# A change to a kernel

A Trainium2 kernel in Tile. Each change is traced through the code before it is run; then its result is given, and at the end why.

## The inputs

From the reference program:

~~~python
D_MODEL = 1024
BATCH = 1
SEQ = 1024
DEPTH = 1
DEC_BATCH = 8
DEC_SEQ = 4
PAST_LEN = 8192
PAGE_SIZE = 128
POOL_WINDOWS = (2, 4, 8, 16)
POOL_GROUPS = len(POOL_WINDOWS)
POOL_WIDTH = D_MODEL
POOL_GROUP_DIM = POOL_WIDTH // POOL_GROUPS
POOL_HIST = max(POOL_WINDOWS) - 1
MLSTM_WIDTH = 2 * D_MODEL
N_HEADS = 4
HEAD_DIM = MLSTM_WIDTH // N_HEADS
CONV_W = 4
PLE_DIM = 256
CHUNK = 128
EPS = 1e-6
F_BIAS_LO = 3.0
F_BIAS_HI = 6.0
SPLIT_SIZES = (POOL_WIDTH, POOL_WIDTH, 2 * MLSTM_WIDTH, MLSTM_WIDTH, MLSTM_WIDTH, MLSTM_WIDTH, 2 * N_HEADS, 2 * D_MODEL)
N_IN = sum(SPLIT_SIZES)
SPLIT_OFFSETS = tuple(int(v) for v in np.cumsum(SPLIT_SIZES)[:-1])
kernel_name = 'hybrid_pool_mlstm_decode_step'
_drawn_inputs = setup_inputs
def setup_inputs(seed: int = 0) -> dict:
    key = jax.random.key(seed)
    ks = jax.random.split(key, 32)
    def nrm(k, shape, s):
        return jax.random.normal(k, shape, jnp.float32) * s
    f_bias = jnp.linspace(F_BIAS_LO, F_BIAS_HI, N_HEADS, dtype=jnp.float32)[None, :] + nrm(ks[21], (DEPTH, N_HEADS), 0.1)
    i_bias = nrm(ks[22], (DEPTH, N_HEADS), 0.1)
    return {
        'x_prompt': nrm(ks[0], (BATCH, SEQ, D_MODEL), 1.0),
        'x_sample': nrm(ks[1], (DEC_BATCH, DEC_SEQ, D_MODEL), 1.0),
        'state_pool': nrm(ks[2], (DEPTH, DEC_BATCH, POOL_HIST, POOL_WIDTH), 1.0),
        'state_conv': nrm(ks[3], (DEPTH, DEC_BATCH, CONV_W - 1, 2 * MLSTM_WIDTH), 1.0),
        'state_mlstm_C': nrm(ks[4], (DEPTH, DEC_BATCH, N_HEADS, HEAD_DIM, HEAD_DIM), HEAD_DIM ** -0.5),
        'state_mlstm_n': nrm(ks[5], (DEPTH, DEC_BATCH, N_HEADS, HEAD_DIM), 0.1),
        'state_mlstm_m': nrm(ks[6], (DEPTH, DEC_BATCH, N_HEADS), 1.0),
        'p_prompt': nrm(ks[7], (DEPTH, BATCH, SEQ, PLE_DIM), 1.0),
        'p_sample': nrm(ks[8], (DEPTH, DEC_BATCH, DEC_SEQ, PLE_DIM), 1.0),
        'norm_w': 1.0 + nrm(ks[9], (DEPTH, D_MODEL), 0.05),
        'w_in': nrm(ks[10], (DEPTH, D_MODEL, N_IN), D_MODEL ** -0.5),
        'b_if': jnp.concatenate([i_bias, f_bias], axis=-1),
        'conv_w': nrm(ks[11], (DEPTH, CONV_W, 2 * MLSTM_WIDTH), CONV_W ** -0.5),
        'conv_b': nrm(ks[12], (DEPTH, 2 * MLSTM_WIDTH), 0.01),
        'pool_w': nrm(ks[13], (DEPTH, POOL_GROUPS, POOL_GROUP_DIM, POOL_GROUP_DIM), POOL_GROUP_DIM ** -0.5),
        'pool_scale': 1.0 + nrm(ks[14], (DEPTH, POOL_WIDTH), 0.05),
        'w_pool_down': nrm(ks[15], (DEPTH, POOL_WIDTH, D_MODEL), POOL_WIDTH ** -0.5),
        'mlstm_norm_w': 1.0 + nrm(ks[16], (DEPTH, MLSTM_WIDTH), 0.05),
        'w_mlstm_down': nrm(ks[17], (DEPTH, MLSTM_WIDTH, D_MODEL), MLSTM_WIDTH ** -0.5),
        'w_out': nrm(ks[18], (DEPTH, D_MODEL, D_MODEL), D_MODEL ** -0.5),
        'w_ple': nrm(ks[19], (DEPTH, PLE_DIM, D_MODEL), PLE_DIM ** -0.5),
        'ple_norm_w': 1.0 + nrm(ks[20], (DEPTH, D_MODEL), 0.05),
        'w_ple_gate': nrm(ks[23], (DEPTH, D_MODEL, D_MODEL), D_MODEL ** -0.5),
        'final_norm_w': 1.0 + nrm(ks[24], (D_MODEL,), 0.05),
    }
def setup_inputs(seed=0):
    import zlib
    import numpy as np
    out = dict(_drawn_inputs(seed))
    spreads = {}
    factors = {'conv_b': 2.695, 'pool_scale': 4.746, 'mlstm_norm_w': 4.308, 'ple_norm_w': 27.224}
    for name, (base, spread) in spreads.items():
        noise = np.random.default_rng([zlib.crc32(name.encode()), seed]).standard_normal(out[name].shape)
        drawn = base * np.exp(spread * noise) if base else spread * noise
        out[name] = __import__('jax').numpy.asarray(drawn.astype(out[name].dtype))
    for name, factor in factors.items():
        out[name] = (out[name] * factor).astype(out[name].dtype)
    return out
~~~

## The kernel

This version passes the check below. Parts that the changes do not touch are left out, as marked.

~~~python
from contextlib import ExitStack
import numpy as np
import concourse.bacc as bacc
import concourse.bass as bass
import concourse.tile as tile
from concourse import bass_utils, mybir
from concourse.masks import make_identity
F32 = mybir.dt.float32
F32R = mybir.dt.float32r
AF = mybir.ActivationFunctionType
ALU = mybir.AluOpType
AX = mybir.AxisListType
PSUM = bass.MemoryType.PSUM
DRAM = bass.MemoryType.DRAM
P = 128
D = 1024
T = 1024
DB, DS = 8, 4
NS = DB * DS
NT = T + NS
H, DH = 4, 512
M = H * DH
KT = D // P
L = 128
NCH = T // L
CW = NT // 3
# ... lines 27 to 29 left out
PH = 15
PLE = 256
KSC = float(DH) ** -0.5
O_PIN, O_PZ, O_Q, O_K = 0, D, 2 * D, 2 * D + M
O_V = 2 * D + 2 * M
O_O = O_V + M
O_Z = O_O + M
O_IF = O_Z + M
# ... lines 38 to 43 stand in the diff
        self.n = 0
        self.bg = None
    def pool(self, name, side="left"):
        st = ExitStack()
        kw = dict(reuse_waits="tile")
        p = st.enter_context(self.tc.tile_pool(name=name, bufs=1, side=side, **kw))
        return p, st
    def t(self, pool, shape, tag, dt=F32, bufs=1):
        self.n += 1
        return pool.tile(list(shape), dt, name=f"{tag}_{self.n}", tag=tag, bufs=bufs)
    def mmps(self):
        return self.t(self.ps, [P, 512], "mm", bufs=self.nmm)
    def miscps(self):
        return self.t(self.ps, [P, 512], "misc", bufs=self.nmisc)
    def hi(self, out, in_, scale=None):
        if scale is None:
            self.nc.scalar.activation(out, in_, AF.Copy)
        else:
            self.nc.scalar.activation(out, in_, AF.Identity, scale=scale)
    def lo(self, out, in_, hi, scale=None):
        if scale is None:
            self.nc.vector.tensor_tensor(out=out, in0=in_, in1=hi.bitcast(F32), op=ALU.subtract)
        else:
            self.nc.vector.scalar_tensor_tensor(out=out, in0=in_, scalar=scale, in1=hi.bitcast(F32),
                                                op0=ALU.mult, op1=ALU.subtract)
    def mm3(self, ps, sh, sl, mh, ml, start, stop):
        mm = self.nc.tensor.matmul
        mm(ps, lhsT=sh, rhs=mh, start=start, stop=False)
        mm(ps, lhsT=sh, rhs=ml, start=False, stop=False)
        mm(ps, lhsT=sl, rhs=mh, start=False, stop=stop)
    def rstd(self, pool, ss, n, rows=P):
        nc = self.nc
        ms = self.t(pool, [P, 1], "rs_ms", bufs=3)
        nc.vector.tensor_scalar(out=ms[:rows], in0=ss, scalar1=1.0 / n, scalar2=EPS, op0=ALU.mult, op1=ALU.add)
        r = self.t(pool, [P, 1], "rs_r", bufs=3)
        nc.gpsimd.tensor_tensor(out=r[:rows], in0=ms[:rows], in1=self.mhalf[:rows], op=ALU.pow)
        return r[:rows]
    def load_w(self, ap, n, scale=None):
        nc = self.nc
        kt = ap.shape[0] // P
        out = []
        for k0 in range(0, kt, 4):
            kk = min(4, kt - k0)
            raw = self.t(self.wp, [P, 4, 256], "wraw", bufs=2)
            nc.sync.dma_start(raw[:, :kk, :n], ap[k0 * P:(k0 + kk) * P].rearrange("(k p) n -> p k n", p=P))
            hi = self.t(self.wp, [P, 4, 256], "whi", F32R, bufs=3)
            lo = self.t(self.wp, [P, 4, 256], "wlo", F32R, bufs=3)
            if scale is None:
                self.hi(hi[:, :kk, :n], raw[:, :kk, :n])
                self.lo(lo[:, :kk, :n], raw[:, :kk, :n], hi[:, :kk, :n])
            else:
                for k in range(kk):
                    s = scale[:, k0 + k:k0 + k + 1]
# ... lines 97 to 110 stand in the diff
                         k == 0, k == kt - 1)
            consume(j, ps)
        if kt == KT:
            self.tick()
    def feed(self, gen, rate):
        self.bg, self.rate, self.acc = gen, rate, 0.0
    def tick(self):
        if self.bg is None:
            return
        self.acc += self.rate
        while self.acc >= 1.0 and self.bg is not None:
            self.acc -= 1.0
            if next(self.bg, None) is None:
                self.bg = None
    def drain(self):
        while self.bg is not None:
            if next(self.bg, None) is None:
                self.bg = None
    def consts(self):
        nc, I = self.nc, self.I
        c = self.cp
        self.ident = self.t(c, [P, P], "ident")
        make_identity(nc, self.ident)
        self.mhalf = self.t(c, [P, 1], "mhalf")
# ... lines 135 to 158 stand in the diff
        nc.gpsimd.affine_select(out=tri, in_=one, pattern=[[1, P]], compare_op=ALU.is_ge, fill=0.0, base=0,
                                channel_multiplier=-1)
        self.cmask = self.t(c, [P, P], "cmask")
        nc.vector.tensor_scalar(out=self.cmask, in0=tri, scalar1=-1.0, scalar2=-NEG, op0=ALU.add, op1=ALU.mult)
        self.bcol = self.t(c, [P, DB], "bcol")
        self.smask = self.t(c, [P, NS], "smask")
        for g in range(4):
            s = slice(32 * g, 32 * g + 32)
            nc.vector.tensor_reduce(out=self.bcol[s, :], in_=self.ident[s, s].rearrange("p (b j) -> p b j", j=DS),
                                    axis=AX.X, op=ALU.add)
            nc.vector.tensor_tensor(out=self.smask[s, :].rearrange("p (b j) -> p b j", j=DS),
                                    in0=tri[s, s].rearrange("p (b j) -> p b j", j=DS),
                                    in1=self.bcol[s, :].unsqueeze(2).to_broadcast([32, DB, DS]), op=ALU.mult)
        nc.vector.tensor_scalar(out=self.smask, in0=self.smask, scalar1=-1.0, scalar2=-NEG, op0=ALU.add, op1=ALU.mult)
        self.brow = self.t(c, [P, DB, NS], "brow")
        nc.gpsimd.memset(self.brow, 0.0)
        for b in range(DB):
            nc.gpsimd.memset(self.brow[:, b, b * DS:(b + 1) * DS], 1.0)
        self.sel = self.t(c, [P, NS], "sel")
        nc.vector.tensor_reduce(out=self.sel, in_=self.ident.rearrange("p (g t) -> p t g", g=4), axis=AX.X,
                                op=ALU.add)
        cnt = self.t(self.ap_, [P, 16], "cnt")
        nc.gpsimd.iota(cnt, pattern=[[1, 16]], base=1, channel_multiplier=0, allow_small_or_imprecise_dtypes=True)
        self.icnt = self.t(c, [P, 16], "icnt")
        nc.vector.reciprocal(self.icnt, cnt)
        self.chist = self.t(c, [P, 32, 24], "chist")
        h1 = self.t(self.ap_, [24, 2 * M], "h1")
        nc.sync.dma_start(h1, I["state_conv"].rearrange("b j f -> (b j) f"))
        for f0 in range(0, 32, 16):
            ps = self.mmps()
            for f in range(16):
# ... lines 190 to 220 stand in the diff
                for a, (x, rows) in enumerate(xs):
                    nc.tensor.transpose(ps[:, a * P:a * P + rows], x[:rows, k * P:(k + 1) * P],
                                        self.ident[:rows, :rows])
                s = slice(i0 * P, i0 * P + w)
# ... lines 225 to 246 stand in the diff
        R, W = H * NCH, L + DS
        gi = self.t(a, [R, W], "gi")
        gf = self.t(a, [R, W], "gf")
        bif = self.t(a, [R, 2], "bif")
        m0 = self.t(a, [R, 1], "m0")
        for x, t_ in ((0, gi), (1, gf)):
            src = gD[4 * x:4 * x + 4]
            nc.sync.dma_start(t_[:, :L], src[:, :T].rearrange("h (c l) -> h c l", l=L))
            nc.sync.dma_start(t_[:, L:], src[:, T:].rearrange("h (b t) -> h b t", t=DS))
            nc.sync.dma_start(bif[:, x:x + 1], I["b_if"][4 * x:4 * x + 4].unsqueeze(1).to_broadcast([4, NCH]))
        nc.sync.dma_start(m0, I["state_mlstm_m"].rearrange("b h -> h b"), allow_slow_non_contiguous=True)
        nc.vector.tensor_scalar(out=gi, in0=gi, scalar1=bif[:, 0:1], scalar2=None, op0=ALU.add)
        nc.vector.tensor_scalar(out=gf, in0=gf, scalar1=bif[:, 1:2], scalar2=None, op0=ALU.add)
        ab = self.t(a, [R, W], "gab")
        nc.vector.scalar_tensor_tensor(out=ab, in0=gf, scalar=-1.0, in1=gf, op0=ALU.mult, op1=ALU.max)
# ... lines 262 to 267 left out
        on = self.t(a, [R, W], "gon")
        nc.vector.memset(on, 1.0)
        for s in (slice(0, L), slice(L, W)):
            nc.vector.tensor_tensor_scan(out=b[:, s], data0=on[:, s], data1=lf[:, s], initial=0.0, op0=ALU.mult,
                                         op1=ALU.add)
        nc.vector.tensor_tensor_scan(out=m[:, :L], data0=lf[:, :L], data1=gi[:, :L], initial=BIG, op0=ALU.add,
                                     op1=ALU.max)
        nc.vector.tensor_tensor_scan(out=m[:, L:], data0=lf[:, L:], data1=gi[:, L:], initial=m0, op0=ALU.add,
# ... lines 276 to 278 left out
        nc.sync.dma_start(endD[0].unsqueeze(1), b[:, L - 1:L])
        nc.sync.dma_start(endD[1].unsqueeze(1), m[:, L - 1:L])
# ... lines 281 to 293 left out
        bm = self.t(a, [R, W], "gbm")
# ... lines 295 to 319 left out
        ps = self.miscps()
# ... lines 321 to 356 left out
    def qk_tile(self, w, f, ft, q_not_k):
# ... lines 358 to 363 left out
        def ev(j, ps):
# ... lines 365 to 372 left out
            if j == 2:
# ... lines 374 to 378 left out
                nc.gpsimd.tensor_copy(self.nc27[:, ft, 3:27].rearrange("p (b t) -> p b t", t=3), zs[:, :, 4:7])
            prev[0] = z
            acc = self.t(g, [P, 376], "acc", bufs=2)
            nc.scalar.activation(acc[:, :tot], z[:, 3:3 + tot], AF.Identity, scale=wc(3), bias=self.cb[:, ft:ft + 1])
            for o in range(3):
                nc.vector.scalar_tensor_tensor(out=acc[:, :tot], in0=z[:, o:o + tot], scalar=wc(o), in1=acc[:, :tot],
                                               op0=ALU.mult, op1=ALU.add)
            sg = self.t(g, [P, 376], "sg", bufs=2)
            nc.scalar.activation(sg[:, :tot], acc[:, :tot], AF.Sigmoid)
            ksc = 1.0 if q_not_k else KSC
            nc.vector.scalar_tensor_tensor(out=out[:, j * CW:j * CW + n], in0=acc[:, :n], scalar=ksc, in1=sg[:, :n],
                                           op0=ALU.mult, op1=ALU.mult)
            if j == 2:
                dst = (self.qs if q_not_k else self.ks)[:, h * 4 + dt, :].rearrange("p (b t) -> p b t", t=DS)
                v = lambda x: x[:, 320:376].rearrange("p (b t) -> p b t", t=7)[:, :, 3:7]
                nc.vector.scalar_tensor_tensor(out=dst, in0=v(acc), scalar=ksc, in1=v(sg), op0=ALU.mult, op1=ALU.mult)
                nc.sync.dma_start(self.qkD[h][:, (0 if q_not_k else 4) + dt, :], out)
        self.fm(w, f, self.hmov, ev)
    def new_conv(self, h, q_not_k):
        nc, O = self.nc, self.O
        f0 = (0 if q_not_k else 16) + h * 4
        ps = self.mmps()
        for f in range(4):
            nc.tensor.transpose(ps[:27, f * P:(f + 1) * P], self.nc27[:, f0 + f, :], self.ident)
        st = self.t(self.gp, [P, 512], "tst", bufs=3)[:27]
        nc.scalar.activation(st, ps[:27, :], AF.Copy)
        s = slice(f0 * P, (f0 + 4) * P)
        nc.sync.dma_start(O["new_conv_prompt"][:, s], st[0:3, :])
        nc.sync.dma_start(O["new_conv_sample"][:, :, s].rearrange("b t f -> (b t) f"), st[3:27, :])
    def tok_group(self, w, kind, h, c0):
        nc = self.nc
        g = self.gp
        def act(st, ps, shape_ps):
            if kind == "v":
                nc.scalar.activation(st, ps, AF.Copy)
            elif kind == "o":
                nc.scalar.activation(st, ps, AF.Sigmoid)
            else:
# ... lines 417 to 422 stand in the diff
                for k in range(KT):
                    s = slice((i + a) * P, (i + a + 1) * P)
                    self.mm3(ps[:, a * 256:(a + 1) * 256], self.hh[:, k, s], self.hl[:, k, s], w[k][0], w[k][1],
                             k == 0, k == KT - 1)
            st = self.t(g, [P, 512], "tst", bufs=3)
            act(st, ps, 512)
            nc.sync.dma_start(dst[i * P:(i + 2) * P, c0:c0 + 256].rearrange("(a p) n -> p a n", p=P),
# ... lines 430 to 459 stand in the diff
                w = self.load_w(I["w_in"][:, off + h * DH + g * 256:off + h * DH + (g + 1) * 256], 256)
                self.tok_group(w, kind, h, g * 256)
    def attn_setup(self):
        nc = self.nc
        a = self.atp
        self.vhi = [self.t(a, [P, 2, 258], f"vhi{i}", F32R) for i in range(1)]
        self.vlo = [self.t(a, [P, 2, 258], f"vlo{i}", F32R) for i in range(1)]
# ... lines 467 to 474 left out
    def attn_step(self, h, c):
        nc, O = self.nc, self.O
        a = self.atp
        s = slice(c * L, (c + 1) * L)
        qk = self.t(a, [P, 8, L], "qk", bufs=2)
# ... lines 480 to 482 left out
        dg = self.t(a, [P, 2, L], "dg", bufs=2)
# ... lines 484 to 491 left out
        v3 = v.rearrange("p (a n) -> p a n", a=2)
        self.hi(vh[:, :, 0:256], v3)
        self.lo(vl[:, :, 0:256], v3, vh[:, :, 0:256])
        r = h * NCH + c
        w_s, emn = self.tok[:, 1, r:r + 1], self.tok[:, 2, r:r + 1]
        ps = self.miscps()
        for d in range(4):
# ... lines 499 to 506 stand in the diff
        cut = lambda x: ((num[:, 0, :258], x[:, 0, :]), (num[:, 1, :256], x[:, 1, :256]))
        for (o_, mh), (_, ml) in zip(cut(vh), cut(vl)):
            self.mm3(o_, ph, pl, mh, ml, True, c == 0)
        if c:
            qg = self.t(a, [P, 4, L], "t2k", bufs=3)
            nc.vector.tensor_tensor(out=qg, in0=qk[:, 0:4, :], in1=dg[:, 1:2, :].to_broadcast([P, 4, L]), op=ALU.mult)
            qh = self.t(a, [P, 4, L], "qh", F32R, bufs=1)
            ql = self.t(a, [P, 4, L], "ql", F32R, bufs=1)
            self.hi(qh, qg)
            self.lo(ql, qg, qh)
            for d in range(4):
                for (o_, mh), (_, ml) in zip(cut(self.Ch[:, d]), cut(self.Cl[:, d])):
                    self.mm3(o_, qh[:, d], ql[:, d], mh, ml, False, d == 3)
        ps = self.miscps()
        for d in range(4):
            nc.tensor.transpose(ps[:, d * P:(d + 1) * P], qk[:, 4 + d, :], self.ident)
# ... lines 523 to 525 left out
        self.hi(kh, ps3, w_s)
        self.lo(kl, ps3, kh, w_s)
        for d in range(4):
            for x, n in ((0, 258), (1, 256)):
                kv = self.t(self.ps, [P, 512], "kv", bufs=2)
                self.mm3(kv[:, :n], kh[:, d], kl[:, d], vh[:, x, :n], vl[:, x, :n], True, True)
                if c == 0:
                    nc.vector.tensor_copy(self.C[:, d, x, :n], kv[:, :n])
                else:
                    nc.vector.scalar_tensor_tensor(out=self.C[:, d, x, :n], in0=self.C[:, d, x, :n],
                                                   scalar=self.dec[:, h * NCH + c, 0:1], in1=kv[:, :n],
                                                   op0=ALU.mult, op1=ALU.add)
            if c < NCH - 1:
                self.hi(self.Ch[:, d], self.C[:, d])
                self.lo(self.Cl[:, d], self.C[:, d], self.Ch[:, d])
# ... lines 541 to 547 left out
        ss = self.t(a, [P, 1], "ss", bufs=2)
        nc.scalar.activation(o, hc, AF.Square, accum_out=ss)
        r = self.rstd(a, ss, DH)
        nc.vector.scalar_tensor_tensor(out=hc, in0=hc, scalar=r, in1=z, op0=ALU.mult, op1=ALU.mult)
        ps = self.miscps()
# ... lines 553 to 563 left out
    def attn_out(self, h):
# ... lines 565 to 568 left out
        ps = self.miscps()
        nc.tensor.transpose(ps[:4, :P], self.C[:, :, 0, 256], self.ident)
        st = self.t(self.atp, [4, P], "nst")
        nc.scalar.activation(st, ps[:4, :P], AF.Copy)
        nc.sync.dma_start(O["new_n_prompt"][h].rearrange("(d p) -> d p", p=P), st)
    def sample(self):
        nc, I, O = self.nc, self.I, self.O
# ... lines 576 to 578 left out
        ps = self.miscps()
# ... lines 580 to 590 left out
        ps = self.miscps()
# ... lines 592 to 621 left out
        ps = self.miscps()
# ... lines 623 to 667 left out
        for src in (self.vSD, self.oSD, self.zSD):
# ... lines 669 to 674 left out
        ss = self.t(a, [P, 1], "sss")
# ... lines 676 to 678 left out
        ps = self.miscps()
# ... lines 680 to 683 left out
    def pool_branch(self):
        nc, I, O = self.nc, self.I, self.O
        a = self.pp
        HW = PH + DS
# ... lines 688 to 692 left out
        for g in range(4):
# ... lines 694 to 708 left out
            for f in range(2):
                ft = g * 2 + f
                ph = self.t(a, [P, NT], "poh", F32R, bufs=2)
                pl = self.t(a, [P, NT], "pol", F32R, bufs=2)
                pooled.append((ph, pl))
                prev = [None]
                def ev(j, ps, f=f, ft=ft, ph=ph, pl=pl, prev=prev):
# ... lines 716 to 735 left out
                    for lv in range(g + 1):
                        sh = 2 ** lv
                        d = self.t(a, [P, UW], "win", bufs=2)
                        lo = 2 * sh - 1
# ... lines 740 to 745 left out
                    if j == 2:
                        ss = s[:, PH + n:].rearrange("p (b t) -> p b t", t=HW)
# ... lines 748 to 760 left out
            for f in range(2):
                ft = g * 2 + f
# ... lines 763 to 768 left out
        for f0 in range(0, KT, 4):
# ... lines 770 to 772 left out
            st = self.t(a, [PH + NS, 512], "npst")
# ... lines 774 to 779 left out
        nc, I = self.nc, self.I
# ... lines 781 to 790 left out
    def split(self, raw, slot, n=NT):
        pool = self.mpA if slot == "A" else self.mpB
        hi = self.t(pool, [P, NT], "mvh" + slot, F32R, bufs=4)
        lo = self.t(pool, [P, NT], "mvl" + slot, F32R, bufs=4)
# ... lines 795 to 797 left out
    def hc_tiles(self, pool, k0, slot, tag="draw"):
        out = []
        for k in range(k0, k0 + 4):
            raw = self.t(pool, [P, NT], tag, bufs=2)
# ... lines 802 to 804 left out
    def hc_sample(self, tiles, k0):
        for k, (hi, lo) in enumerate(tiles, k0):
            raw = self.hcS[:, k // 4, k % 4, :]
            self.hi(hi[:, T:], raw)
            self.lo(lo[:, T:], raw, hi[:, T:])
    def downs(self, first):
        nc, I = self.nc, self.I
        e = self.ep
        bm = [self.t(e, [P, NT], f"bm{f}") for f in range(KT)]
        movs = [first + self.hc_tiles(e, 4, "B1"), None]
        self.hc_sample(movs[0], 0)
        for half in range(2):
# ... lines 817 to 822 left out
            for g in range(4):
                w = self.load_w(I["w_mlstm_down"][half * D:(half + 1) * D, g * 256:(g + 1) * 256], 256,
                                scale=self.mnw[:, half * 8:half * 8 + 8])
                for f in range(2):
                    ft = g * 2 + f
                    sb = None
                    if half:
                        sb = self.t(e, [P, NT], "sg", bufs=2)
                        nc.sync.dma_start(sb, self.sgD[1][ft])
                    def ev(j, ps, ft=ft, half=half, sb=sb):
                        s = slice(j * CW, (j + 1) * CW)
                        if half == 0:
                            nc.scalar.activation(bm[ft][:, s], ps[:, :CW], AF.Copy)
                            return
                        nc.vector.tensor_tensor(out=bm[ft][:, s], in0=ps[:, :CW], in1=bm[ft][:, s], op=ALU.add)
                        nc.vector.tensor_tensor(out=bm[ft][:, s], in0=bm[ft][:, s], in1=sb[:, s], op=ALU.mult)
                    self.fm(w, f, mov, ev)
        mov = []
        for k in range(KT):
            raw = self.t(e, [P, NT], "draw", bufs=2)
# ... lines 843 to 848 stand in the diff
                ft = g * 2 + f
                sa = self.t(e, [P, NT], "sg", bufs=2)
                nc.sync.dma_start(sa, self.sgD[0][ft])
                def ev(j, ps, ft=ft, sa=sa):
                    s = slice(j * CW, (j + 1) * CW)
# ... lines 854 to 870 stand in the diff
            nc.sync.dma_start(x[:rows], I["p_prompt"][i * P:(i + 1) * P, :] if i < 8 else I["p_sample"])
            ps = self.miscps()
# ... lines 873 to 878 stand in the diff
        self.xn = []
# ... lines 880 to 917 stand in the diff
    def tail_ple(self):
        nc, I, O = self.nc, self.I, self.O
# ... lines 920 to 951 stand in the diff
        def psum(name, mm, misc):
            st = ExitStack()
# ... lines 954 to 960 stand in the diff
        self.vD = [self.t(d, [T, DH], f"vD{h}") for h in range(H)]
        self.oD = [self.t(d, [T, DH], f"oD{h}") for h in range(H)]
        self.zD = [self.t(d, [T, DH], f"zD{h}") for h in range(H)]
        self.hcD = [self.t(d, [P, 4, T], f"hcD{h}") for h in range(H)]
        self.vSD = self.t(d, [H, NS, DH], "vSD")
        self.oSD = self.t(d, [H, NS, DH], "oSD")
        self.zSD = self.t(d, [H, NS, DH], "zSD")
        self.actD = [self.t(d, [P, NT], f"actD{k}") for k in range(KT)]
        self.sgD = [[self.t(d, [P, NT], f"sgD{x}{k}") for k in range(KT)] for x in range(2)]
        self.cp, _c = self.pool("const")
        self.wp, _w = self.pool("weights")
# ... lines 972 to 978 stand in the diff
        self.gp, _g = self.pool("gemm")
        self.qs = self.t(self.cp, [P, 16, NS], "qs")
        self.ks = self.t(self.cp, [P, 16, NS], "ks")
# ... lines 982 to 993 stand in the diff
            self.feed(self.attn(h), 0.45)
        _g.close()
        self.pp, _p = self.pool("gates2")
        _s = []
        last = self.bg
        def rest():
            yield from last
            _at.close()
            self.sp, st = self.pool("sample", "right")
            _s.append(st)
            self.rate = RATE_S
            yield from self.sample()
        self.feed(rest(), RATE_A)
        self.merge_gates(range(5))
        _p.close()
        self.pp, _p = self.pool("poolb")
        self.pool_branch()
        _p.close()
# ... lines 1012 to 1014 left out
        first = self.hc_tiles(self.pp, 0, "A", "sz")
        self.merge_gates(range(7, 8))
        self.drain()
        _s[0].close()
        _p.close()
        _h.close()
        _ps.close()
        _ps = psum("psD", 6, 2)
        self.mpB, _mb = self.pool("movB", "right")
        self.ep, _e = self.pool("downs")
        self.downs(first)
        _e.close()
        _ma.close()
        self.fp, _f = self.pool("tail")
        self.tail_out()
        _mb.close()
        self.lp, _l = self.pool("last", "right")
        self.tail_ple()
        for st in (_l, _f, _w, _c, _ps):
# ... lines 1034 to 1045 left out
def kernel(**inputs):
    nc = bacc.Bacc("TRN2", target_bir_lowering=False, num_devices=1)
    I = {k: nc.dram_tensor(k, s, F32, kind="ExternalInput").ap() for k, s in INS.items()}
# ... lines 1049 to 1052 left out
    res = bass_utils.run_bass_kernel_spmd(nc, [arrays], core_ids=[0]).results[0]
    return tuple(np.asarray(res[k]).reshape(s) for k, (_, s) in OUTS.items())
~~~

## The check

Each version is built for the chip and then run in the instruction-level simulator with its race detector on. The run must end, and the outputs must be finite and agree with the reference within bounds. A version can fail by a data race, a semaphore race, a deadlock, NaN or inf, wrong values, a read of memory that it has not written, or a refusal by the build. The simulator fills memory that was never written with NaN and refuses most reads of bytes that still belong to an earlier tile. Tile gives a tile its slot at its first write; tiles of one tag take their slots in the order in which the code first writes them, while other ready work may be reordered; a deadlock over slots is found when the kernel is built.

## Change 1, to the kernel above

~~~diff
--- before.py
+++ after.py
@@ -38,6 +38,7 @@
 O_GA = O_IF + 2 * H
 O_GB = O_GA + D
 RATE_A, RATE_S = 1.0, 1.5
+XS_POOL = True
 class Trunk:
     def __init__(self, ctx, nc, tc, I, O):
         self.ctx, self.nc, self.tc, self.I, self.O = ctx, nc, tc, I, O
@@ -97,14 +98,28 @@
                     self.hi(hi[:, k, :n], raw[:, k, :n], s)
                     self.lo(lo[:, k, :n], raw[:, k, :n], hi[:, k, :n], s)
             for k in range(kk):
-                out.append((hi[:, k, :n], lo[:, k, :n]))
+                out.append((hi[:, k, :n], lo[:, k, :n], raw[:, k, :n]))
         return out
+    def few(self, ps, rows, w):
+        kt = len(w)
+        for k in range(kt):
+            g = slice(32 * (k % 4), 32 * (k % 4) + 32)
+            self.nc.tensor.matmul(ps[g, :], lhsT=rows[:, k, :], rhs=w[k][2], start=k < 4, stop=k >= kt - 4)
+    def sum4(self, out, ps, pool, groups=4):
+        nc = self.nc
+        n = out.shape[-1]
+        tmp = self.t(pool, [NS, 3, 256], "part")
+        for g in range(1, groups):
+            nc.scalar.activation(tmp[:, g - 1, :n], ps[32 * g:32 * g + 32, :], AF.Copy)
+        nc.vector.tensor_tensor(out=out, in0=ps[0:NS, :], in1=tmp[:, 0, :n], op=ALU.add)
+        for g in range(2, groups):
+            nc.vector.tensor_tensor(out=out, in0=out, in1=tmp[:, g - 1, :n], op=ALU.add)
     def fm(self, w, f, mov, consume):
         kt = len(w)
         for j in range(3):
             ps = self.mmps()
             for k in range(kt):
-                wh, wl = w[k]
+                wh, wl = w[k][:2]
                 mh, ml = mov[k]
                 s = slice(j * CW, (j + 1) * CW)
                 self.mm3(ps[:, :CW], wh[:, f * P:(f + 1) * P], wl[:, f * P:(f + 1) * P], mh[:, s], ml[:, s],
@@ -135,24 +150,24 @@
         nc.vector.memset(self.mhalf, -0.5)
         self.ones = self.t(c, [P, 1], "ones")
         nc.vector.memset(self.ones, 1.0)
-        vc = self.t(c, [P, 72 + P], "vcols")
-        self.nw, self.pw = vc[:, 0:8], vc[:, 8:16]
+        self.vc = self.t(c, [P, 72 + P], "vcols")
+        self.nw = self.vc[:, 0:8]
+    def consts2(self):
+        nc, I = self.nc, self.I
+        c, vc = self.cp, self.vc
+        self.pw = vc[:, 8:16]
         self.pscale, self.mnw = vc[:, 16:24], vc[:, 24:40]
         self.cb = vc[:, 40:72]
         self.cw = vc[:, 72:72 + P].rearrange("p (j f) -> p j f", j=4)
-        v1 = self.t(self.ap_, [72, P], "v1")
-        for o, n, name in ((0, 8, "norm_w"), (8, 8, "ple_norm_w"), (16, 8, "pool_scale"), (24, 16, "mlstm_norm_w"),
-                           (40, 32, "conv_b")):
-            nc.sync.dma_start(v1[o:o + n, :], I[name].rearrange("(a b) -> a b", b=P))
+        v1 = self.t(self.ap_, [64, P], "v1")
+        for o, n, name in ((8, 8, "ple_norm_w"), (16, 8, "pool_scale"), (24, 16, "mlstm_norm_w"), (40, 32, "conv_b")):
+            nc.sync.dma_start(v1[o - 8:o - 8 + n, :], I[name].rearrange("(a b) -> a b", b=P))
         v2 = self.t(self.ap_, [P, P], "v2")
         nc.sync.dma_start(v2, I["conv_w"].rearrange("j (f p) -> (j f) p", p=P))
         ps = self.mmps()
-        nc.tensor.transpose(ps[:, :72], v1, self.ident[:72, :72])
+        nc.tensor.transpose(ps[:, 8:72], v1, self.ident[:64, :64])
         nc.tensor.transpose(ps[:, 72:72 + P], v2, self.ident)
-        nc.vector.tensor_copy(vc, ps[:, :72 + P])
-    def consts2(self):
-        nc, I = self.nc, self.I
-        c = self.cp
+        nc.vector.tensor_copy(vc[:, 8:], ps[:, 8:72 + P])
         one = self.t(self.ap_, [P, P], "one")
         nc.gpsimd.memset(one, 1.0)
         tri = self.t(self.ap_, [P, P], "tri")
@@ -190,31 +205,38 @@
                 nc.tensor.transpose(ps[:, f * 24:(f + 1) * 24], h1[:, (f0 + f) * P:(f0 + f + 1) * P],
                                     self.ident[:24, :24])
             nc.vector.tensor_copy(self.chist[:, f0:f0 + 16, :], ps[:, :384].rearrange("p (f r) -> p f r", r=24))
-    def norm_in(self):
+    def norm_in(self, between):
         nc, I = self.nc, self.I
         hp = self.hp
         self.hh = self.t(hp, [P, KT, NT], "hh", F32R)
         self.hl = self.t(hp, [P, KT, NT], "hl", F32R)
-        self.stack = self.t(hp, [P, KT, P], "stack", F32R)
-        nc.gpsimd.memset(self.stack.bitcast(F32), 0.0)
+        self.hs = self.t(hp, [P, KT, NS], "hs")
         self.hmov = [(self.hh[:, k, :], self.hl[:, k, :]) for k in range(KT)]
+        v0 = None
         for i0, n in ((0, 3), (3, 3), (6, 3)):
             xs = []
             for i in range(i0, i0 + n):
                 rows = P if i < 8 else NS
                 x = self.t(self.ap_, [P, D], "x", bufs=6)
-                src = I["x_prompt"][i * P:(i + 1) * P, :] if i < 8 else I["x_sample"]
-                nc.sync.dma_start(x[:rows], src)
+                nc.sync.dma_start(x[:rows], I["x_prompt"][i * P:(i + 1) * P, :] if i < 8 else I["x_sample"])
+                xs.append((x, rows))
+            if v0 is None:
+                v0 = self.t(self.ap_, [8, P], "v0")
+                nc.sync.dma_start(v0, I["norm_w"].rearrange("(a b) -> a b", b=P))
+                ps = self.mmps()
+                nc.tensor.transpose(ps[:, :8], v0, self.ident[:8, :8])
+                nc.vector.tensor_copy(self.nw, ps[:, :8])
+            for i, (x, rows) in enumerate(xs, i0):
                 junk = self.t(self.ap_, [P, D], "xj", bufs=2)
                 ss = self.t(self.ap_, [P, 1], "xss", bufs=3)
-                if i % 2:
+                if i % 3 == 1:
                     nc.vector.scalar_tensor_tensor(out=junk[:rows], in0=x[:rows], scalar=1.0, in1=x[:rows],
                                                    op0=ALU.mult, op1=ALU.mult, accum_out=ss[:rows])
                 else:
                     nc.scalar.activation(junk[:rows], x[:rows], AF.Square, accum_out=ss[:rows])
                 r = self.rstd(self.ap_, ss[:rows], D, rows)
-                nc.vector.tensor_scalar(out=x[:rows], in0=x[:rows], scalar1=r, scalar2=None, op0=ALU.mult)
-                xs.append((x, rows))
+                eng = nc.gpsimd if XS_POOL else nc.vector
+                eng.tensor_scalar(out=x[:rows], in0=x[:rows], scalar1=r, scalar2=None, op0=ALU.mult)
             w = sum(r for _, r in xs)
             for k in range(KT):
                 ps = self.mmps()
@@ -225,22 +247,30 @@
                 nw = self.nw[:, k:k + 1]
                 self.hi(self.hh[:, k, s], ps[:, :w], nw)
                 self.lo(self.hl[:, k, s], ps[:, :w], self.hh[:, k, s], nw)
-        nc.vector.tensor_copy(self.stack[:, :, 0:NS], self.hh[:, :, T:].bitcast(F32))
-        nc.vector.tensor_copy(self.stack[:, :, NS:2 * NS], self.hl[:, :, T:].bitcast(F32))
+            if i0 == 0:
+                between()
+        nc.vector.tensor_tensor(out=self.hs, in0=self.hh[:, :, T:].bitcast(F32), in1=self.hl[:, :, T:].bitcast(F32),
+                                op=ALU.add)
     def gates(self):
         nc, I, O = self.nc, self.I, self.O
         a, d, c = self.ap_, self.dp, self.cp
         raw = self.t(a, [P, KT, 8], "gw")
         nc.sync.dma_start(raw, I["w_in"][:, O_IF:O_IF + 8].rearrange("(k p) n -> p k n", p=P))
-        wh = self.t(a, [P, KT, P], "gwh", F32R)
-        wl = self.t(a, [P, KT, P], "gwl", F32R)
-        nc.gpsimd.memset(wh.bitcast(F32), 0.0)
-        nc.gpsimd.memset(wl.bitcast(F32), 0.0)
-        self.hi(wh[:, :, 0:8], raw)
-        self.lo(wl[:, :, 0:8], raw, wh[:, :, 0:8])
+        wg = self.t(a, [P, KT, P], "gwh", F32R)
+        nc.gpsimd.memset(wg.bitcast(F32), 0.0)
+        self.hi(wg[:, :, 0:8], raw)
+        self.lo(wg[:, :, 32:40], raw, wg[:, :, 0:8])
         g8 = self.t(a, [8, NT], "g8")
-        self.fm([(wh[:, k], wl[:, k]) for k in range(KT)], 0, self.hmov,
-                lambda j, ps: nc.scalar.activation(g8[:, j * CW:(j + 1) * CW], ps[0:8, :CW], AF.Copy))
+        g8l = self.t(a, [8, NT], "g8l")
+        for j in range(3):
+            s = slice(j * CW, (j + 1) * CW)
+            ps = self.mmps()
+            for k in range(KT):
+                for x in range(2):
+                    nc.tensor.matmul(ps[:, :CW], lhsT=wg[:, k], rhs=self.hmov[k][x][:, s], start=k == 0 and x == 0,
+                                     stop=k == KT - 1 and x == 1)
+            nc.scalar.activation(g8l[:, s], ps[32:40, :CW], AF.Copy)
+            nc.vector.tensor_tensor(out=g8[:, s], in0=ps[0:8, :CW], in1=g8l[:, s], op=ALU.add)
         gD = self.t(d, [8, NT], "g8D")
         nc.sync.dma_start(gD, g8)
         yield True
@@ -417,6 +447,18 @@
                 nc.scalar.activation(st, ps, AF.Sigmoid)
                 nc.vector.tensor_tensor(out=st, in0=ps, in1=st, op=ALU.mult)
         dst = {"v": self.vD, "o": self.oD, "z": self.zD}[kind][h]
+        ps = self.mmps()
+        self.few(ps[:, :256], self.hs, w)
+        st = self.t(g, [NS, 2, 256], "tss")
+        self.sum4(st[:, 1], ps[:, :256], g)
+        res = st[:, 1]
+        if kind != "v":
+            res = st[:, 0]
+            nc.scalar.activation(res, st[:, 1], AF.Sigmoid)
+            if kind == "z":
+                nc.vector.tensor_tensor(out=res, in0=res, in1=st[:, 1], op=ALU.mult)
+        sd = {"v": self.vSD, "o": self.oSD, "z": self.zSD}[kind]
+        nc.sync.dma_start(sd[h, :, c0:c0 + 256], res)
         for i in range(0, 8, 2):
             ps = self.mmps()
             for a in range(2):
@@ -430,30 +472,17 @@
                               st.rearrange("p (a n) -> p a n", a=2))
             if i in (2, 6):
                 self.tick()
-        ps = self.mmps()
-        for k in range(KT):
-            for x in range(2):
-                nc.tensor.matmul(ps[:, :256], lhsT=self.stack[:, k, :], rhs=w[k][x], start=(k == 0 and x == 0),
-                                 stop=(k == KT - 1 and x == 1))
-        st = self.t(g, [NS, 512], "tss")
-        nc.scalar.activation(st[:, 256:], ps[NS:2 * NS, :256], AF.Copy)
-        nc.vector.tensor_tensor(out=st[:, 256:], in0=ps[0:NS, :256], in1=st[:, 256:], op=ALU.add)
-        if kind == "v":
-            res = st[:, 256:]
-        else:
-            nc.scalar.activation(st[:, :256], st[:, 256:], AF.Sigmoid)
-            if kind == "z":
-                nc.vector.tensor_tensor(out=st[:, :256], in0=st[:, :256], in1=st[:, 256:], op=ALU.mult)
-            res = st[:, :256]
-        sd = {"v": self.vSD, "o": self.oSD, "z": self.zSD}[kind]
-        nc.sync.dma_start(sd[h, :, c0:c0 + 256], res)
-    def head_gemm(self, h):
+    def head_gemm(self, h, first=None, then=None):
         I = self.I
         for off, isq in ((O_Q, True), (O_K, False)):
             for g in range(2):
-                w = self.load_w(I["w_in"][:, off + h * DH + g * 256:off + h * DH + (g + 1) * 256], 256)
+                w = first or self.load_w(I["w_in"][:, off + h * DH + g * 256:off + h * DH + (g + 1) * 256], 256)
+                first = None
                 for f in range(2):
                     self.qk_tile(w, f, (0 if isq else 16) + h * 4 + g * 2 + f, isq)
+                if then is not None:
+                    then()
+                    then = None
             self.new_conv(h, isq)
         for off, kind in ((O_V, "v"), (O_O, "o"), (O_Z, "z")):
             for g in range(2):
@@ -499,8 +528,8 @@
             nc.tensor.matmul(ps[:, :L], lhsT=qk[:, 4 + d, :], rhs=qk[:, d, :], start=d == 0, stop=d == 3)
         p = self.t(a, [P, L], "p", bufs=1)
         nc.vector.tensor_tensor(out=p, in0=ps[:, :L], in1=dg[:, 0], op=ALU.mult)
-        ph = self.t(a, [P, L], "ph", F32R, bufs=2)
-        pl = self.t(a, [P, L], "pl", F32R, bufs=2)
+        ph = self.t(a, [P, L], "ph", F32R)
+        pl = self.t(a, [P, L], "pl", F32R)
         self.hi(ph, p)
         self.lo(pl, p, ph)
         num = self.t(self.ps, [P, 2, 512], "num")
@@ -843,6 +872,7 @@
             nc.sync.dma_start(raw, self.actD[k])
             mov.append(self.split(raw, "A" if k < 4 else "B2"))
         self.mmov = []
+        self.ms = self.t(self.cp, [P, KT, NS], "ms")
         for g in range(4):
             w = self.load_w(I["w_pool_down"][:, g * 256:(g + 1) * 256], 256)
             for f in range(2):
@@ -854,17 +884,19 @@
                     nc.vector.tensor_tensor(out=sa[:, s], in0=ps[:, :CW], in1=sa[:, s], op=ALU.mult)
                     nc.vector.tensor_tensor(out=bm[ft][:, s], in0=bm[ft][:, s], in1=sa[:, s], op=ALU.add)
                 self.fm(w, f, mov, ev)
+                nc.gpsimd.tensor_copy(self.ms[:, ft, :], bm[ft][:, T:])
                 self.mmov.append(self.split(bm[ft], "B1" if ft < 4 else "B2"))
-    def tiles(self):
-        return [(slice(i * P, (i + 1) * P), slice(0, P)) for i in range(8)] + [(slice(NT - P, NT), slice(P - NS, P))]
     def tail_out(self):
         nc, I, O = self.nc, self.I, self.O
         f = self.fp
+        self.ss = self.t(f, [P, 9, 4], "ssum")
         self.x2 = x2 = [self.t(f, [P, D], f"x2_{i}") for i in range(9)]
         for i in range(8):
             nc.sync.dma_start(x2[i], I["x_prompt"][i * P:(i + 1) * P, :])
-        self.peh = self.t(f, [P, 2, NT], "peh", F32R)
-        self.pel = self.t(f, [P, 2, NT], "pel", F32R)
+        nc.sync.dma_start(x2[8][:NS], I["x_sample"])
+        self.peh = self.t(f, [P, 2, T], "peh", F32R)
+        self.pel = self.t(f, [P, 2, T], "pel", F32R)
+        self.pes = self.t(f, [P, 2, NS], "pes")
         for i in range(9):
             rows = P if i < 8 else NS
             x = self.t(f, [P, PLE], "pe")
@@ -873,6 +905,9 @@
             for k in range(2):
                 nc.tensor.transpose(ps[:, k * P:k * P + rows], x[:rows, k * P:(k + 1) * P], self.ident[:rows, :rows])
             v = ps[:, :256].rearrange("p (k r) -> p k r", k=2)[:, :, :rows]
+            if i == 8:
+                nc.scalar.activation(self.pes, v, AF.Copy)
+                continue
             s = slice(i * P, i * P + rows)
             self.hi(self.peh[:, :, s], v)
             self.lo(self.pel[:, :, s], v, self.peh[:, :, s])
@@ -880,38 +915,53 @@
         for g in range(4):
             c = slice(g * 256, (g + 1) * 256)
             w = self.load_w(I["w_out"][:, c], 256)
-            xs = self.t(f, [P, 256], "xs")
-            nc.sync.dma_start(xs[P - NS:], I["x_sample"][:, c])
-            for i, (cols, rr) in enumerate(self.tiles()):
+            ps = self.mmps()
+            self.few(ps[:, :256], self.ms, w)
+            d = self.t(f, [NS, 256], "dlt")
+            self.sum4(d, ps[:, :256], f)
+            nc.vector.tensor_tensor(out=x2[8][:NS, c], in0=d, in1=x2[8][:NS, c], op=ALU.add)
+            for i in range(8):
                 ps = self.mmps()
                 for k in range(KT):
                     mh, ml = self.mmov[k]
+                    cols = slice(i * P, (i + 1) * P)
                     self.mm3(ps[:, :256], mh[:, cols], ml[:, cols], w[k][0], w[k][1], k == 0, k == KT - 1)
-                if i < 8:
-                    nc.vector.tensor_tensor(out=x2[i][:, c], in0=ps[:, :256], in1=x2[i][:, c], op=ALU.add)
-                else:
-                    nc.vector.tensor_tensor(out=x2[i][:NS, c], in0=ps[rr, :256], in1=xs[rr, :],
-                                            op=ALU.add)
+                nc.vector.tensor_tensor(out=x2[i][:, c], in0=ps[:, :256], in1=x2[i][:, c], op=ALU.add)
+                self.square(i, g)
                 if g == 3 and i < 3:
                     self.xn.append(self.norm_t(i, f))
+    def square(self, i, g):
+        nc, f = self.nc, self.fp
+        n = P if i < 8 else NS
+        junk = self.t(f, [P, 256], "junk")
+        nc.scalar.activation(junk[:n], self.x2[i][:n, g * 256:(g + 1) * 256], AF.Square,
+                             accum_out=self.ss[:n, i, g:g + 1])
+    def rows_rstd(self, i):
+        nc, f = self.nc, self.fp
+        n = P if i < 8 else NS
+        ss = self.t(f, [P, 1], "ss", bufs=3)
+        nc.vector.tensor_reduce(out=ss[:n], in_=self.ss[:n, i, :], axis=AX.X, op=ALU.add)
+        return self.rstd(f, ss[:n], D, n)
     def norm_t(self, i, pool):
         nc = self.nc
         f, n = self.fp, (P if i < 8 else NS)
+        r = self.rows_rstd(i)
         xn = self.t(f, [P, D], "xn")
-        ss = self.t(f, [P, 1], "ss", bufs=3)
-        nc.scalar.activation(xn[:n], self.x2[i][:n], AF.Square, accum_out=ss[:n])
-        r = self.rstd(f, ss[:n], D, n)
         nc.vector.tensor_scalar(out=xn[:n], in0=self.x2[i][:n], scalar1=r, scalar2=None, op0=ALU.mult)
-        xh = self.t(pool, [P, KT, P], f"xh{i}", F32R)
-        xl = self.t(pool, [P, KT, P], f"xl{i}", F32R)
-        if n < P:
-            nc.gpsimd.memset(xh.bitcast(F32), 0.0)
-            nc.gpsimd.memset(xl.bitcast(F32), 0.0)
+        if i < 8:
+            xh = self.t(pool, [P, KT, P], f"xh{i}", F32R)
+            xl = self.t(pool, [P, KT, P], f"xl{i}", F32R)
+        else:
+            xh, xl = self.t(pool, [P, KT, NS], "xns"), None
         for k0 in range(0, KT, 4):
             ps = self.miscps()
             for k in range(4):
                 nc.tensor.transpose(ps[:, k * P:k * P + n], xn[:n, (k0 + k) * P:(k0 + k + 1) * P], self.ident[:n, :n])
             v = ps.rearrange("p (k r) -> p k r", k=4)[:, :, :n]
+            if i == 8:
+                nc.vector.tensor_tensor(out=xh[:, k0:k0 + 4, :], in0=v,
+                                        in1=self.pw[:, k0:k0 + 4].unsqueeze(2).to_broadcast([P, 4, NS]), op=ALU.mult)
+                continue
             self.hi(xh[:, k0:k0 + 4, :n], v)
             self.lo(xl[:, k0:k0 + 4, :n], v, xh[:, k0:k0 + 4, :n])
         return xh, xl
@@ -920,32 +970,47 @@
         f, l = self.fp, self.lp
         fnw = self.t(l, [P, D], "fnw")
         nc.sync.dma_start(fnw, I["final_norm_w"].partition_broadcast(P))
-        for i in range(3, 9):
+        for g in range(4):
+            self.square(8, g)
+        xs, _ = self.norm_t(8, l)
+        for i in range(3, 8):
             self.xn.append(self.norm_t(i, l))
         for g in range(4):
             c = slice(g * 256, (g + 1) * 256)
             w = self.load_w(I["w_ple_gate"][:, c], 256, scale=self.pw)
-            wp = self.load_w(I["w_ple"][:, c], 256)
-            for i, (cols, rr) in enumerate(self.tiles()):
+            wp = None
+            for i in [8] + list(range(8)):
                 n = P if i < 8 else NS
                 x2 = self.x2[i]
-                xh, xl = self.xn[i]
                 ps = self.mmps()
-                for k in range(2):
-                    self.mm3(ps[:, 256:], self.peh[:, k, cols], self.pel[:, k, cols], wp[k][0], wp[k][1], k == 0, k == 1)
-                for k in range(KT):
-                    self.mm3(ps[:, :256], xh[:, k], xl[:, k], w[k][0], w[k][1], k == 0, k == KT - 1)
                 sg = self.t(l, [P, 256], "sg", bufs=2)
-                nc.scalar.activation(sg[:n], ps[:n, :256], AF.Sigmoid)
-                nc.vector.tensor_tensor(out=sg[:n], in0=ps[rr, 256:], in1=sg[:n], op=ALU.mult)
+                if i < 8:
+                    cols = slice(i * P, (i + 1) * P)
+                    xh, xl = self.xn[i]
+                    for k in range(2):
+                        self.mm3(ps[:, 256:], self.peh[:, k, cols], self.pel[:, k, cols], wp[k][0], wp[k][1], k == 0,
+                                 k == 1)
+                    for k in range(KT):
+                        self.mm3(ps[:, :256], xh[:, k], xl[:, k], w[k][0], w[k][1], k == 0, k == KT - 1)
+                    nc.scalar.activation(sg, ps[:, :256], AF.Sigmoid)
+                    nc.vector.tensor_tensor(out=sg, in0=ps[:, 256:], in1=sg, op=ALU.mult)
+                else:
+                    d = self.t(f, [NS, 256], "dlt")
+                    self.few(ps[:, :256], xs, w)
+                    wp = self.load_w(I["w_ple"][:, c], 256)
+                    self.few(ps[:, 256:], self.pes, wp)
+                    self.sum4(d, ps[:, :256], f)
+                    nc.scalar.activation(sg[:NS], d, AF.Sigmoid)
+                    self.sum4(d, ps[:, 256:], f, 2)
+                    nc.vector.tensor_tensor(out=sg[:NS], in0=d, in1=sg[:NS], op=ALU.mult)
                 nc.vector.tensor_tensor(out=x2[:n, c], in0=sg[:n], in1=x2[:n, c], op=ALU.add)
+                self.square(i, g)
                 if g == 3:
-                    junk = self.t(f, [P, D], "xn")
-                    ss = self.t(f, [P, 1], "ss", bufs=3)
-                    nc.scalar.activation(junk[:n], x2[:n], AF.Square, accum_out=ss[:n])
-                    r = self.rstd(f, ss[:n], D, n)
-                    nc.vector.scalar_tensor_tensor(out=x2[:n], in0=x2[:n], scalar=r, in1=fnw[:n], op0=ALU.mult,
-                                                   op1=ALU.mult)
+                    r = self.rows_rstd(i)
+                    for c0 in (0, 512):
+                        y = slice(c0, c0 + 512)
+                        nc.vector.scalar_tensor_tensor(out=x2[:n, y], in0=x2[:n, y], scalar=r, in1=fnw[:n, y],
+                                                       op0=ALU.mult, op1=ALU.mult)
                     nc.sync.dma_start(O["y_prompt"][i * P:(i + 1) * P, :] if i < 8 else O["y_sample"], x2[:n])
     def run(self):
         ctx, tc = self.ctx, self.tc
@@ -954,7 +1019,7 @@
             self.nmm, self.nmisc = mm, misc
             self.ps = st.enter_context(tc.tile_pool(name=name, bufs=1, space=PSUM, reuse_waits="tile"))
             return st
-        _ps = psum("ps", 3, 1)
+        _ps = psum("psA", 7, 1)
         self.dp = ctx.enter_context(tc.tile_pool(name="dram", bufs=1, space=DRAM))
         d = self.dp
         self.qkD = [self.t(d, [P, 8, T], f"qkD{h}") for h in range(H)]
@@ -972,7 +1037,8 @@
         self.hp, _h = self.pool("hT", "right")
         self.ap_, _a = self.pool("start", "right")
         self.consts()
-        self.norm_in()
+        first = []
+        self.norm_in(lambda: first.append(self.load_w(self.I["w_in"][:, O_Q:O_Q + 256], 256)))
         self.consts2()
         _a.close()
         self.ap_, _a = self.pool("gates", "right")
@@ -982,12 +1048,18 @@
         self.hcS = self.t(self.cp, [P, H, 4, NS], "hcS")
         self.nc27 = self.t(self.cp, [P, 32, 27], "nc27")
         gates = self.gates()
-        next(gates)
-        self.feed(gates, 0.5)
+        def then():
+            next(gates)
+            self.feed(gates, 0.5)
         for h in range(H):
-            self.head_gemm(h)
+            if h == 0:
+                self.head_gemm(h, first[0], then)
+            else:
+                self.head_gemm(h)
             self.drain()
             if h == 0:
+                _ps.close()
+                _ps = psum("ps", 3, 1)
                 _a.close()
                 self.atp, _at = self.pool("attn", "right")
                 self.attn_setup()
~~~

### Trace

1. Hunks in order.
 - `XS_POOL` flag.
 - `load_w` returns triples including `raw`. New `few` does fp32 matmuls into four 32-partition groups of one bank. New `sum4` adds tag "part". `fm` unpacks `[:2]`.
 - `vcols` is split: `nw` is filled in `norm_in`, columns 8 on in `consts2`.
 - `norm_in` gets tile `hs`, tag "v0", a `between` callback, and its scale on GpSimd.
 - `gates` uses one weight tile `wg` and adds `g8l`.
 - `tok_group` does the sample rows first, from `hs`. `head_gemm` takes `first` and `then`.
 - `ph`/`pl` go to one buffer.
 - `downs` writes `ms` in the const pool.
 - The tail adds `ssum`, `pes`, "dlt", "junk", "xns", with per-block squares.
 - `run` opens psA 7+1, and reopens ps 3+1 after head 0.

2. `few` at kt = 8. k=0 writes `ps[0:32]` with start, k=1 `ps[32:64]`, k=2 `ps[64:96]`, k=3 `ps[96:128]`. k=4..7 add with start False and stop True. Does one group's start clear another's bits? The Trainium skill's PSUM page says the zero region is the bank times the quadrants written, so the four groups are independent. M=32 fills each quadrant exactly. Outputs at 0/32/64/96 are legal column tiles. All share the row tile (K=128), so the row-tile collision does not arise. At kt = 2, k=0,1 have start and stop (k >= -2), and only quadrants 0 and 1 are written.

3. `sum4`. ACT copies `ps[32g:32g+32]` into `tmp[:, g-1]` on partitions 0..31. DVE then adds `ps[0:32]` (its one PSUM input) with `tmp[:,0]`, then `tmp[:,1]` and `tmp[:,2]`. With groups=2 only `tmp[:,0]` is written and read, so quadrants 2 and 3 are never touched. Every byte read was written.

4. Operand types. `hs`, `ms`, `xns`, `pes` are F32 and `wraw` is F32, so no fp32/fp32r mix occurs. Shapes are [128,32] and [128,256], giving [32,256].

5. Lifetime of `raw`, two slots. A KT=8 load takes both slots. `few` in `tok_group` precedes the next `load_w`, so the next write waits on reads already ahead of it in code. In `tail_ple`, w takes raw slots 0 and 1. `self.few(ps[:, :256], xs, w)` comes before `wp = self.load_w(...)`, whose raw reuses slot 0 and whose hi/lo take the third slots. The next g takes raw slot 1, then wp's. Its hi waits for matmuls at i=7. No cycle. In that order `wp` also exists before i=0 uses it, since i=8 comes first.

6. The early weight. `between` runs once at i0=0 and loads the O_Q block, with no scale. Nothing printed loads weights before `head_gemm(0, first[0], then)`. There `w = first or ...` uses it, `first = None` follows, and the second g loads its own. It is the same slice that g=0 would load (h=0). No stale slot.

7. `vcols`. v0 [8,128] is transposed into `ps[:, :8]` and copied to `self.nw` before the first `self.hi(..., nw)`. In `consts2` the rows of v1 are 0:8, 8:16, 16:32 and 32:64. The transpose lands in `ps[:, 8:72]`, conv in 72:200, and the copy is `vc[:, 8:]` from `ps[:, 8:200]`: 192 columns each. So pw is columns 8:16, pscale 16:24, mnw 24:40 and cb 40:72, as before. Printed readers of those come later.

8. `norm_in` loops. The group (0,3) loads three x tiles, then squares them; i=1,4,7 go on DVE, the rest on ACT. x has 6 slots, three per group, so group 2 waits on group 0's transposes. GpSimd scales SBUF x by r [P,1], and no PSUM is involved. i=8 has 32 rows. `hs` = hh+hl is read only after both are written.

9. `gates`. `wg` is zeroed, columns 0:8 get hi, and 32:40 get raw minus hi. Sixteen matmuls per j run into one bank, with start only at k=0,x=0 and stop at k=7,x=1. Rows 0..7 hold hi·h and rows 32..39 lo·h. `ps[32:40]` starts on a quadrant and goes to `g8l` on partitions 0..7, then the add. The sum is the full product. `self.ap_` is read at `next(gates)`, when pool "gates" is current. `self.drain()` precedes `_a.close()`, so the delayed start is harmless.

10. PSUM totals. psA has 7+1 = 8 banks. After head 0 comes 3+1, with num 2 and kv 2, again 8. The swap follows `drain`, before `attn_setup`. The old pool's mm tiles have their readers in code before the new pool's writers, so Tile's tracking orders them.

11. `tok_group`. Tag "tss" is [NS,2,256]. Raw in `st[:,1]`, sigmoid in `st[:,0]`, product for z. `res` goes to `sd[h, :, c0:c0+256]`, and v takes `st[:,1]`. Same values as before.

12. `ph`/`pl` with one buffer: both are written before their own `mm3` readers, and the next step's write waits for those. p already has one buffer. No holder waits on a later tile.

13. SBUF in the attention phase: ms +1024, stack to hs −3072, part +3072, ph/pl −1024; net 0. In `tail_out` beside movB, in bytes:
 - movB 16×4224 = 67584.
 - weights 32768.
 - fp: x2 36864, peh+pel 16384, pes 256, ssum 144, pe 1024, part 3072, dlt 1024, junk 1024, xn 4096, xh/xl 24576, small columns about 300: about 88764.
 - The visible const tiles come to roughly 17.8 thousand.

 The total is about 206.9 thousand against about 212,800. Some const tiles are left out, so this is near but below. In `tail_ple` movB is gone, and xh8/xl8 (8192) become xns (1024). Gates phase: gwh/gwl −4096, g8l +4224, far smaller than the attention pool.

14. `downs`. `self.ms[:, ft, :]` copies `bm[ft][:, T:]` on GpSimd (SBUF both sides) after `fm` has finished j=2, so it carries the pool term. `tail_out` reads all eight slices afterwards.

15. Tail sums. `square(i, g)` follows each x2 column update, and `norm_t(i<3)` comes at g==3 after `square(i,3)`. Rows 3..7 have all four by then. `square(8,g)` runs four times before `norm_t(8)`. In `tail_ple` the same `ss` columns are overwritten. Does an earlier read lose its value? All eight `norm_t` reads come first in code, so the write waits. The passing code used accum_out on fresh tiles, so it does not add to old contents. At g=3 all four columns hold new sums, and the final scaling covers 0:512 and 512:1024.

16. Scaling for the sample gate. `few` uses unscaled raw, while xns is multiplied by `self.pw[:, k0:k0+4]`, which equals the scale on w for prompt rows. w_ple and w_out carry no scale. The product agrees.

17. Shared bank in `tail_ple`, i=8. The second `few` at `ps[:, 256:]` clears bits in quadrants 0 and 1, but the first group had finished; only bits go, not data. For i<8 the ple group finishes before the gate group starts. `sum4` reads are tracked against the matmuls.

18. Removed names. `self.stack` and `self.tiles` have no printed user left. Triples could break an unseen two-way unpack; those lines are left out, and the printed users are `fm`, `w[k][0]`, `w[k][1]` and `few`.

19. Weighing: no fault found. The riskiest new access is the four column groups sharing one bank with separate starts, closed by `g = slice(32 * (k % 4), ...)` giving each its own quadrant. Remaining doubt lies in the tail's SBUF total and the unseen lines. The forecast is a pass.

Verdict before the run: it passes the check (chance of passing: 83 in 100).

### Result

The version passed the check.

## Why change 1 passed

A near version deadlocked:

~~~text
DeadlockException: Deadlock detected!
Tile wraw_3276_22869 (needed by I-22870, InstDMACopy from kernel.py::89) is waiting for a slot of tag 'wraw' of pool 'weights' (bufs=2); all of that tag's slots are held by wraw_3270_22845, wraw_3273_22857.
If the tiles on a line above must be live at the same time, raise bufs= for their tag or give some of them another tag.
  line 1121, in kernel: with tile.TileContext(nc, schedule_with_timeline_sim=True) as tc, ExitStack() as ctx:
~~~

From that version to this one:

~~~diff
--- before.py
+++ after.py
@@ -979,5 +979,5 @@
             c = slice(g * 256, (g + 1) * 256)
             w = self.load_w(I["w_ple_gate"][:, c], 256, scale=self.pw)
-            wp = self.load_w(I["w_ple"][:, c], 256)
+            wp = None
             for i in [8] + list(range(8)):
                 n = P if i < 8 else NS
@@ -997,6 +997,7 @@
                 else:
                     d = self.t(f, [NS, 256], "dlt")
+                    self.few(ps[:, :256], xs, w)
+                    wp = self.load_w(I["w_ple"][:, c], 256)
                     self.few(ps[:, 256:], self.pes, wp)
-                    self.few(ps[:, :256], xs, w)
                     self.sum4(d, ps[:, :256], f)
                     nc.scalar.activation(sg[:NS], d, AF.Sigmoid)
~~~

The riskiest place is tag `wraw` in `tail_ple`. It has `bufs=2`, and `load_w` with eight k-tiles fills both slots. Because `few` multiplies by `w[k][2]`, which is the raw tile itself, both slots stay held until `self.few(ps[:, :256], xs, w)` has read them.

This version issues that call first, then `wp = self.load_w(I["w_ple"][:, c], 256)`, then `self.few(ps[:, 256:], self.pes, wp)`. The w_ple copy therefore waits only on readers of w's raw tiles (the conversions and the `xs` matmuls) already ahead of it.

The near version loaded `wp` first and issued the `pes` call before the `xs` call. Its message shows the result: `wraw_3276_22869`, needed by `InstDMACopy` I-22870, waits while `wraw_3270_22845` and `wraw_3273_22857` hold all slots. Those two are likely the halves of w. Their release needs the `xs` matmuls, which stand behind `pes` matmuls that need the waiting copy.

The rule comes from code and message together: a slot is freed only after its tile's last reader. Whether moving only the load, or only the `few` call, would have been enough is not run.

The four column groups of `few` are kept apart by `g = slice(32 * (k % 4), 32 * (k % 4) + 32)`.

On a chip. No chip run of this version is shown, and a pass in the simulator leaves that open.

The trace in hindsight. The forecast was right, and step 5 decided it: it placed the `xs` call before the `wp` load and found no cycle. The near run confirms that this order matters.

Step 15 is false in "All eight norm_t reads come first". Three calls in `tail_out`, one for row 8 and five for rows 3 to 7 make nine. All nine still precede the overwrites, so its conclusion holds. Its remark that accum_out does not add to old contents was inferred from earlier use, not from a rule.

Step 13's 17.8 thousand for the visible const tiles is too high: the printed shapes, from `ident` to `ms`, sum to about 16.9 thousand bytes, and tiles such as `self.tok` and `self.dec` have no printed shape. Step 18 left unseen unpackings open. The pass settles both for the build and the simulator, with the space total and the triples accepted.

To carry over. When a change makes a matmul read a staging tile that was formerly freed after conversion, count that tag's slots and check that every reader of the held tiles is issued before any instruction that needs the next load of the tag.
